# A change to a kernel

A Trainium2 kernel in Tile. Each change is traced through the code before it is run; then its result is given, and at the end why.

## The inputs

From the reference program:

~~~python
D_MODEL = 1024
BATCH = 1
SEQ = 512
DEPTH = 2
HEAD_DIM = 64
D_MIX = D_MODEL
DN_HEADS = 6
DN_WIDTH = DN_HEADS * HEAD_DIM
FX_HEADS = 6
FX_WIDTH = FX_HEADS * HEAD_DIM
POOL_GROUPS = 4
POOL_WIDTH = D_MIX - DN_WIDTH - FX_WIDTH
POOL_GROUP_DIM = POOL_WIDTH // POOL_GROUPS
POOL_WINDOWS = (2, 4, 8, 16)
CONV_WIDTH = 4
DN_CHUNK = 64
FX_BLOCK = 128
D_FF = 2816
N_EXPERTS = 8
TOP_K = 2
D_FF_EXPERT = 1536
N_DENSE = (DEPTH + 1) // 2
N_MOE = DEPTH // 2
EPS = 1e-6
N_IN = 4 * DN_WIDTH + 2 * DN_HEADS + 3 * FX_WIDTH + FX_HEADS + POOL_WIDTH
F32 = jnp.float32
DEPTH_2 = 1
CHUNK = 64
N_MEM = 256
A_HEADS = 8
A_HEAD_DIM = 64
A_WIDTH = A_HEADS * A_HEAD_DIM
DECAY_LORA = 64
AAA_LORA = 64
GATE_LORA = 128
LNX_EPS = 64e-5
B_BLOCKS = 8
B_WIDTH = 512
B_BLOCK_DIM = B_WIDTH // B_BLOCKS
B_CONV = 4
LRU_C = 8.0
X_HEADS = 4
X_HEAD_DIM = D_MODEL // X_HEADS
FFN_CONV = 3
NORM_EPS = 1e-6
RWKV_COLS = 3 * A_WIDTH + DECAY_LORA + AAA_LORA + GATE_LORA
_drawn_inputs = setup_inputs
def setup_inputs(seed=0):
    out = dict(first_inputs(seed))
    for name, value in second_inputs(seed + 1).items():
        if name != "x":
            out[name + "_2"] = value
    return out
def setup_inputs(seed=0):
    import zlib
    import numpy as np
    out = dict(_drawn_inputs(seed))
    spreads = {}
    factors = {'fx_qnorm': 3.849,
     'fx_knorm': 3.444,
     'b_in_2': 2.725,
     'k_k_2': 8.0,
     'k_a_2': 3.254,
     'lnx_g_2': 4.09,
     'lnx_b_2': 8.0,
     'conv_b_b_2': 3.892,
     'b_rg_a_2': 8.0,
     'b_rg_x_2': 8.0,
     'norm_x_g_2': 8.0,
     'norm_mem_g_2': 7.849,
     'ffn_conv_b_2': 33.618,
     'norm_ffn_g_2': 8.0}
    for name, (base, spread) in spreads.items():
        noise = np.random.default_rng([zlib.crc32(name.encode()), seed]).standard_normal(out[name].shape)
        drawn = base * np.exp(spread * noise) if base else spread * noise
        out[name] = __import__('jax').numpy.asarray(drawn.astype(out[name].dtype))
    for name, factor in factors.items():
        out[name] = (out[name] * factor).astype(out[name].dtype)
    return out
~~~

## The kernel

This version passes the check below. Parts that the changes do not touch are left out, as marked.

~~~python
import math
import numpy as np
from contextlib import ExitStack
import concourse.bass as bass
import concourse.tile as tile
import concourse.bacc as bacc
from concourse import mybir
from concourse.bass_utils import run_bass_kernel_spmd
F32 = mybir.dt.float32
F32R = mybir.dt.float32r
I32 = mybir.dt.int32
U32 = mybir.dt.uint32
# ... lines 13 to 17 left out
D, T, NM = 1024, 512, 256
DFF, DFE, NE = 2816, 1536, 8
# ... lines 20 to 162 left out
class Fibers:
# ... lines 164 to 176 left out
    def add(self, gen, rank=0):
# ... lines 178 to 188 left out
    def _ready(self, f):
# ... lines 190 to 192 left out
        if isinstance(w, str):
# ... lines 194 to 196 left out
    def run(self):
        while self.q:
            r = [(self._ready(f), f) for f in self.q]
            r = [(t, f) for t, f in r if t is not None]
# ... lines 201 to 210 left out
            if isinstance(f[3], str):
                self.banks[f[3]].remove(min(self.banks[f[3]]))
            try:
                w = next(f[2])
                f[3] = w if isinstance(w, (Event, str)) else self.t + w
            except StopIteration:
                self.q.remove(f)
class Tensor:
    def __init__(self, nc):
        self.nc, self.F = nc, None
    def _cost(self, r, c=4):
        n = int(np.prod(r.shape[1:]))
        if self.F:
            k = r.shape[0]
# ... lines 225 to 232 left out
class Net:
    def __init__(self, tc, es, A, po):
        self.tc, self.nc, self.A, self.po = tc, tc.nc, A, po
        self.pe = Tensor(tc.nc)
        self.F = Fibers({})
        pool = lambda n, b, **k: es.enter_context(tc.tile_pool(name=n, bufs=b, **k))
        self.C = pool("c", 1)
        self.W = pool("w", 2)
        self.P = pool("p", 2, space=PSUM)
        self.D = pool("d", 1, space=DRAM)
        nc = self.nc
        self.cst = self.C.tile([128, CA.shape[1]], F32, name="cst")
        nc.scalar.dma_start(self.cst, A["consts"])
        self.epst = {}
        self.H, self.P2 = None, es
    def load_x(self, src, eng=None, mark=None):
        self.X = []
        for c in range(8):
            x = self.t("X", "h")
            i = (eng or self.nc.sync).dma_start(x, src[:, c])
            if mark is not None:
                self.after(i, mark)
            self.X.append(x)
    def spill_x(self):
        d = self.D.tile([128, 8, T], F32, name="xd", tag="xd", bufs=2)
        for c in range(8):
            self.nc.scalar.dma_start(d[:, c], self.X[c])
        return d
    def after(self, later, earlier):
        self.tc.add_manual_dep(later.ins, earlier.ins.name,
                               mybir.DependencyInfo(mybir.DependencyClass.NoSync, mybir.DependencyReason.DATA),
                               reason="order")
    def const(self, n):
        o, w = CO[n]
        return self.cst[:, o:o + w]
    def p(self, n, c=None):
        o, w = self.po[n]
        return self.par[:, o:o + w] if c is None else self.par[:, o + c:o + c + 1]
    def bias(self, v):
        if v not in self.epst:
            t = self.C.tile([128, 1], F32, name=f"eps{len(self.epst)}")
            self.nc.vector.memset(t, v)
            self.epst[v] = t
        return self.epst[v]
    def scope(self, bufs):
        self.BUFS = bufs
        es = ExitStack()
        self.M = es.enter_context(self.tc.tile_pool(name="m", bufs=1, reuse_waits="tile"))
        if bufs is not self.BM:
            a = self.A["params2" if bufs is self.B2 else "params1"]
            self.par = self.M.tile([128, a.shape[1]], F32, name="par")
            self.nc.scalar.dma_start(self.par, a)
        return es
    B1 = {"x": 16, "fxt": 3, "h": 16, "z": 8, "t": 5, "u": 3, "g": 4, "q": 3, "k2": 9, "B": 2}
    BM = {"h": 12, "t": 3, "u": 3, "rw": 8, "wh": 3, "wl": 2, "xa": 2, "xb": 2, "xh": 2, "xl": 2, "xs": 2,
          "hid": 2, "sg": 2, "hs": 2, "th": 1, "tl": 1, "tsec": 1, "y": 2, "ys": 1}
    B2 = {"x": 16, "h": 12, "t": 5, "u": 3, "q": 6, "MQ": 4, "G": 4, "SV": 1}
    def t(self, name, tag="t", shape=(128, T), dt=F32, bufs=None):
        p = self.H if self.H is not None and tag == "h" else self.M
        return p.tile(list(shape), dt, name=name, tag=tag, bufs=bufs or self.BUFS.get(tag, 1))
    def sm(self, name, n):
        return self.M.tile([128, n], F32, name=name, tag="s_" + name, bufs=1)
    def ps(self, name="pm", shape=(128, T)):
        return self.P.tile(list(shape), F32, name=name, tag=name, bufs={"pm": 2, "pf": 3, "px": 3}[name])
    def split(self, src, name, tag="x", scale=None):
        nc = self.nc
        hi = self.t(name + "h", tag, dt=F32R)
        lo = self.t(name + "l", {"h": "z"}.get(tag, tag), dt=F32R)
        if scale is None:
            nc.scalar.activation(hi, src, AF.Copy)
            nc.vector.tensor_tensor(lo, src, hi.bitcast(F32), op=ALU.subtract)
        else:
            nc.scalar.activation(hi, src, AF.Copy, scale=scale)
            nc.vector.scalar_tensor_tensor(lo, src, scale, hi.bitcast(F32), op0=ALU.mult, op1=ALU.subtract)
        return hi, lo
    def split2(self, src, hi, lo):
        self.mark = self.nc.scalar.activation(hi, src, AF.Copy)
        self.lomark = self.nc.vector.tensor_tensor(lo, src, hi.bitcast(F32), op=ALU.subtract)
        return hi, lo
    def hid_tiles(self, n):
        if "SV" not in self.BUFS:
            return [(self.t("hidh", "h", dt=F32R), self.t("hidl", "z", dt=F32R)) for _ in range(n)]
        lo = self.t("hidl", "SV", (128, 8, T), F32R)
        hi = [self.t("hidh", "G", (128, 4, T), F32R) for _ in range(2)]
        return [(hi[k // 4][:, k % 4], lo[:, k]) for k in range(n)]
    def wload(self, src, dims, eng=None, tag=None, mark=None):
# ... lines 319 to 321 left out
        hi = self.W.tile([128, 1024], F32R, name="whi")[:, :n]
        i = nc.sync.dma_start(raw, src)
        if mark is not None:
            self.after(i, mark)
        nc.scalar.activation(hi, raw, AF.Copy)
        lo = self.W.tile([128, 1024], F32R, name="wlo")[:, :n]
        (eng or nc.vector).tensor_tensor(lo, raw, hi.bitcast(F32), op=ALU.subtract)
# ... lines 329 to 332 left out
        return r(hi), r(lo)
    def acc(self, ps, ops, first=True, last=True, skip=False):
        n = len(ops)
        for j, (l, r) in enumerate(ops):
            self.pe.matmul(ps, l, r, start=first and j == 0, stop=last and j == n - 1,
                                  skip_group_check=skip)
    def mm3(self, ps, trip, first=True, last=True):
        ops = []
        for (wh, wl, ah, al) in trip:
            ops += [(wh, ah), (wh, al), (wl, ah)]
        self.acc(ps, ops, first, last)
    def lin(self, ps, w, acts, first=True, last=True):
        self.mm3(ps, [(w[0][:, k], w[1][:, k], a[0], a[1]) for k, a in enumerate(acts)], first, last)
    def norm_split(self, g, eng=None):
        acts = [self.split(self.X[c], "xs", "x", g[:, c:c + 1]) for c in range(8)]
        return acts, self.squares(eng)
    def rstd(self, acc, n=D, eps=EPS, tag="pm"):
        return now(self.rstd_(acc, n, eps, tag))
    def rstd_(self, acc, n=D, eps=EPS, tag="px", done=lambda r: None, rtag="R"):
        nc = self.nc
        w = acc.shape[-1] // 128
        yield tag
        ps = self.ps(tag)
        for i in range(w):
            self.pe.matmul(ps[:, i:i + 1], acc[:, 128 * i:128 * i + 128], self.const("ones")[:, 0:1],
                           start=True, stop=True)
        r = self.C.tile([128, 4], F32, name="rtm", tag="rtm", bufs=2)[:, :w]
        nc.scalar.activation(r, ps[:, :w], AF.Sqrt, scale=1.0 / n, bias=self.bias(eps))
# ... lines 361 to 371 left out
        R = self.t("Rbc", rtag)[:, :128 * w]
        nc.scalar.activation(R, pb, AF.Copy)
        self.F.rel(tag, 1.0)
        return R, r
    def tinv(self, nj, B):
# ... lines 377 to 382 left out
        for j in range(nj):
            for r in B.halves:
                o = Dp[r, :, 8 * j:8 * j + 8].rearrange("p x u -> p u x")
                nc.vector.scalar_tensor_tensor(o, B(j, r, slice(0, 8), slice(32, 64)), c32("msk")[r],
                                               B(j, r, slice(0, 8), slice(0, 32)), op0=ALU.mult, op1=ALU.add)
# ... lines 388 to 391 left out
        nc.gpsimd.memset(bass.AP(tensor=Tl.tensor, offset=Tl.offset, ap=[list(Tl.ap[0]), [33, 32]]), 1.0)
        lv = lambda a, off, dims: bass.AP(tensor=a.tensor, offset=a.offset + off, ap=[list(a.ap[0])] + dims)
        for i in range(1, 16):
            pr = self.t("ipr")[:, :2 * i * i].rearrange("p (t k j) -> p t k j", t=2, k=i)
            A_ = lv(Lt, i * 32, [[528, 2], [0, i], [1, i]])
            T_ = lv(Tl, 0, [[528, 2], [1, i], [32, i]])
# ... lines 398 to 406 left out
        F = self.F
# ... lines 408 to 465 left out
    def tok_T(self, src, shift=0):
# ... lines 467 to 480 left out
        nc.scalar.activation(e, ab, AF.Exp, scale=-1.0)
# ... lines 482 to 490 left out
    def tm_group(self, src, kb, w, acts, outs, shared=False, eng=None):
        nb = 8 // kb
        for b in range(nb):
            hi, lo = self.wload(src[b], (kb, w), eng)
            for n in range(len(outs)):
                ns = slice(128 * n, 128 * n + 128)
                ops = []
                for kk in range(kb):
                    ah, al = acts[kb * b + kk]
                    ops += [(ah[:, ns], hi[:, kk]), (ah[:, ns], lo[:, kk]), (al[:, ns], hi[:, kk])]
                self.acc(outs[n], ops, b == 0 and not (shared and n % 2), b == nb - 1, shared)
# ... lines 502 to 515 left out
    def glin(self, ps, w, acts, first=True, last=True):
        n = len(acts)
        for k, a in enumerate(acts):
            self.mm3(ps, [(w[0][:, k], w[1][:, k], a[0], a[1])], first and k == 0, last and k == n - 1)
            yield 0
    def mixer(self, l, xd=None, moe=False):
        nc, A, L = self.nc, self.A, f"L{l}."
        F = self.F = self.pe.F = Fibers({"pm": 2, "pf": 3, "px": 3})
        on, done, rel = F.event, F.set, F.rel
        wq, wfv, wfx = A[f"wq{l}"], A[f"wfv{l}"], A[f"wfx{l}"]
# ... lines 526 to 528 left out
        specs += [(self.flat(wq[m]), (8, 128), pool) for m in order]
        specs += [(self.flat(wfx[j, b]), (4, 256), pool) for j in range(3) for b in range(2)]
        specs += [(self.flat(wq[m]), (8, 128), pool) for m in (12, 13, 9, 10, 11)]
        specs += [(self.flat(A[f"wo_a{l}"][m]), (3, 128)) for m in range(8)]
        specs += [(self.flat(A[f"wo_b{l}"][m]), (5, 128)) for m in range(8)]
        if moe:
            specs += self.mem_specs()
        get = self.stream(specs)
        if xd is not None:
            self.load_x(xd)
        acts, acc = self.norm_split(self.p(L + "n1"), nc.gpsimd)
        if xd is None:
            xd = self.spill_x()
        ident, bones, tri64 = self.const("ident"), self.const("bones"), self.const("tri64")
        g = {}
        cx = lambda a: a.rearrange("p (c x) -> p c x", c=8)
        tt, ts, stt, act = (nc.vector.tensor_tensor, nc.vector.tensor_scalar, nc.vector.scalar_tensor_tensor,
                            nc.scalar.activation)
        s24 = lambda n: self.sm(n, 24).rearrange("p (j c) -> p j c", j=3)
        bc = lambda a: a[:, :, None].to_broadcast([128, 8, 64])
        bx = lambda a: a[:, None, :].to_broadcast([128, 8, 64])
        fv = self.t("fv", "fv", (128, 4, 384))
        gt = self.sm("gt", 72).rearrange("p (n g) -> p n g", n=4)
        rk, br, ekd, lst, hb, nbe, qe, ssk, oss = (s24(n) for n in ("rk", "br", "ekd", "lst", "hb", "nbe", "qe", "ssk",
                                                                   "oss"))
        ssqt = self.sm("ssqt", 24).rearrange("p (j n h) -> p j n h", j=3, n=4)
        nck = self.sm("nck", 24).rearrange("p (n h) -> p n h", n=4)
        fg = self.sm("fg", 2)
        ts(fg[:, 0:1], self.p(L + "fq"), 0.125, None, op0=ALU.mult)
        nc.vector.memset(fg[64:128, 0:1], 1.0)
        nc.vector.tensor_copy(fg[:, 1:2], self.p(L + "fk"))
        hon = self.sm("hon", 1)
        ts(hon, self.p(L + "on"), 0.5, None, op0=ALU.mult)
        idr, car = self.causal_r()
        tri_x = self.state_tri()
        kF, KB, Q, kT, qd = ([None] * 3 for _ in range(5))
        MQ = {}
        BV = self.t("BV", "B", (128, 3, 8, 64))
        oT = self.t("oT", "B", (128, 3, 8, 64))
        xt, fo, zs, py, dn = [None] * 3, [None] * 3, [], [], []
        def silu2(y, out, tag="t"):
            th = self.t("th", tag)
            act(th, y, AF.Tanh, scale=0.5)
            if len(out.shape) == 3:
                th, y = cx(th), cx(y)
            stt(out, th, 1.0, y, op0=ALU.add, op1=ALU.mult)
        def conv(m, ps, out):
            raw, y = self.t("raw"), self.t("cy")
            tt(raw, ps, g["R"], op=ALU.mult)
            act(y, raw, AF.Copy, scale=self.p(L + "cv3", m))
            for s in range(1, 4):
                stt(y[:, s:], raw[:, :T - s], self.p(L + f"cv{3 - s}", m), y[:, s:], op0=ALU.mult, op1=ALU.add)
            silu2(y, out)
        def rstd():
            yield on("acc")
# ... lines 584 to 586 left out
            g["R"], _ = yield from self.rstd_(acc, done=got)
            done(1.0, "R")
        def dense():
# ... lines 590 to 613 left out
            for j in range(3):
# ... lines 615 to 623 left out
                for n in range(4):
# ... lines 625 to 628 left out
                    sq = self.t("fsq")[:, :256].rearrange("p (s h d) -> p s h d", s=2, h=2)
# ... lines 630 to 661 left out
            for j, y in enumerate(py):
                yield "pm"
                po = self.ps("pm")
# ... lines 665 to 743 left out
        def keys():
            for j in range(3):
# ... lines 746 to 750 left out
                sq = self.t("hsq")
# ... lines 752 to 782 left out
        def qnorm(j):
            yield on("c", j)
            sq = self.t("hsq")
# ... lines 786 to 851 left out
        def scan():
# ... lines 853 to 914 left out
            for j in range(3):
                sq = self.t("hsq")
# ... lines 917 to 956 left out
        def attend(k):
            for u in range(k, 24, 3):
# ... lines 959 to 966 left out
                N = 128 * (i + 1)
# ... lines 968 to 1007 left out
    def tm(self, kb, get, acts, outs, shared=False, at=lambda b, n: None):
        nb = 8 // kb
        for b in range(nb):
            hi, lo = get()
            for n in range(len(outs)):
                ns = slice(128 * n, 128 * n + 128)
                at(b, n)
                for kk in range(kb):
                    ah, al = acts[kb * b + kk]
                    first, last = b == 0 and kk == 0 and not (shared and n % 2), b == nb - 1 and kk == kb - 1
# ... lines 1018 to 1063 left out
    def ffn(self, gu, dns, g, groups, act=None, out=None):
        nc = self.nc
        acts, acc = self.norm_split(g)
        R = None
        for gi, (a, b) in enumerate(groups):
            hid = []
            hs = self.hid_tiles(b - a)
            for f in range(a, b):
                pp = []
                for s in range(2):
# ... lines 1074 to 1077 left out
                    if R is None:
                        R, _ = self.rstd(acc)
# ... lines 1080 to 1089 left out
    def closing(self, dn, hid, out):
        nc, g, H = self.nc, self.p("B.nfin"), T // 2
        add = nc.vector.tensor_tensor
        def norm(hs, acc):
# ... lines 1094 to 1104 left out
            R = self.ps("px")[:, :H]
# ... lines 1106 to 1110 left out
        def weights(m):
            if m < 2:
                return self.wload(self.flat(dn[m]), (n, 128))
            raw, hi = self.t("raw", "MQ", (128, 1024))[:, :128 * n], self.t("dwh", "q", (128, 1024), F32R)[:, :128 * n]
            nc.sync.dma_start(raw, self.flat(dn[m]))
            nc.scalar.activation(hi, raw, AF.Copy)
            lo = []
            for a, b in ((0, 4), (4, n)):
                s, p = slice(128 * a, 128 * b), self.t("dwl", "x", dt=F32R)[:, :128 * (b - a)]
                self.after(nc.vector.tensor_tensor(p, raw[:, s], hi[:, s].bitcast(F32), op=ALU.subtract), self.lomark)
                lo += [p[:, 128 * k:128 * k + 128] for k in range(b - a)]
            return [hi[:, 128 * k:128 * k + 128] for k in range(n)], lo
        prev, n, W = None, len(hid), []
        for h in range(2):
            hs = slice(H * h, H * h + H)
            acc = self.t("nacc")[:, :H]
            for m in range(8):
# ... lines 1128 to 1130 left out
                ps = self.ps("pm")[:, :H]
                self.mm3(ps, [(wh[k], wl[k], a[:, hs], b[:, hs]) for k, (a, b) in enumerate(hid)])
                x = self.X[m][:, hs]
                add(x, x, ps, op=ALU.add)
                if m == 0:
                    nc.scalar.activation(acc, x, AF.Square)
                else:
                    sq = self.t("nsq")[:, :H]
                    nc.scalar.activation(sq, x, AF.Square)
                    add(acc, acc, sq, op=ALU.add)
                if m == 2 and prev:
                    norm(*prev)
            prev = hs, acc
        norm(*prev)
    def mix2(self, xd=None):
        nc, A = self.nc, self.A
        F = self.F = self.pe.F = Fibers({"pm": 2, "pf": 3, "px": 3, "q": 6})
# ... lines 1148 to 1156 left out
        for kind, m in plan:
            if kind == "wb":
                specs += [(self.flat(A["b_wb"][i]), (4, 128)) for i in m]
            elif kind == "out":
                specs += [(self.flat(A["b_wa"][i]), (4, 128)) for i in range(8)]
                specs += [(self.flat(A["b_mo"][i]), (8, 128)) for i in range(8)]
            else:
                specs.append((self.flat(A["b_wi"][m]), (8, 128), None if kind == "x" else pool))
        get = self.stream(specs)
        if xd is not None:
            self.load_x(xd)
        acts, acc = self.norm_split(self.p("B.n1") if xd is not None else self.gain)
        if xd is None:
            xd = self.spill_x()
        st = {}
        cx = lambda a: a.rearrange("p (c x) -> p c x", c=8)
        hv = (slice(0, 64), slice(64, 128))
        stt, ts, tt, act = (nc.vector.scalar_tensor_tensor, nc.vector.tensor_scalar, nc.vector.tensor_tensor,
                            nc.scalar.activation)
        M_, A_, S_ = ALU.mult, ALU.add, ALU.subtract
        mm = self.pe.matmul
        small, used = self.M.tile([128, 144], F32, name="b2small", bufs=1), [0]
# ... lines 1179 to 1182 left out
        ts(omu, self.p("B.mu"), -1.0, 1.0, op0=M_, op1=A_)
        tt(mub, self.p("B.mu"), self.p("B.bi")[:, 0:14], op=M_)
        hw0, ha0, hka, oka, hga, hgx = (pc(n, 4) for n in ("hw0", "ha0", "hka", "oka", "hga", "hgx"))
        for o, n in ((hw0, "w0"), (ha0, "a0"), (hka, "ka"), (hga, "ga"), (hgx, "gx")):
            ts(o, self.p("B." + n), 0.5, None, op0=M_)
        ts(oka, hka, -1.0, 1.0, op0=M_, op1=A_)
        hbi = pc("hbi", 16)
        ts(hbi, self.p("B.bi")[:, 22:38], 0.5, None, op0=M_)
        c1, mc1, cb2 = pc("c1", 4), pc("mc1", 4), pc("cb2", 4)
        ts(c1, self.p("B.lam"), -1.0, None, op0=M_)
        spl = self.softplus(c1, 4, "lr")
        ts(c1, spl, 4.0, None, op0=M_)
        ts(mc1, spl, -4.0, None, op0=M_)
        tt(cb2, self.p("B.cw3"), self.p("B.bi")[:, 14:18], op=M_)
        tt(cb2, cb2, self.p("B.cb"), op=A_)
        LC = pc("LC", 32).rearrange("p (j c) -> p j c", j=4)
        rg = self.t("rg", "lw", (128, 2, 4, 64))
        nc.scalar.dma_start(rg, A["b_rg"])
        lora = self.t("lora", "lora")
        nc.scalar.dma_start(lora, A["b_lora"][:, 0])
# ... lines 1203 to 1210 left out
        def rstd():
            yield 14.0
            st["R"], _ = yield from self.rstd_(acc)
# ... lines 1214 to 1363 left out
        SV = self.t("SV", "SV", (128, 8, 2, 4, 64))
        for h in range(2):
            nc.gpsimd.memset(SV[hv[h], 0, h], 0.0)
        def keys():
            yield "pf"
            ssq = self.ps("pf")
            for j in range(4):
                yield on("k", j)
                sq = self.t("ksq")
# ... lines 1373 to 1484 left out
        def scan():
# ... lines 1486 to 1547 left out
            sq = []
# ... lines 1549 to 1594 left out
    def route(self, g, at, chunk=None):
# ... lines 1596 to 1602 left out
        acc = self.t("nacc")
        yield "px"
        ps = self.ps("px")
        for c in range(8):
            yield at(c)
            if c:
                sq = self.t("nsq")
                act(sq, self.X[c], AF.Square)
                nc.gpsimd.tensor_tensor(acc, acc, sq, op=ALU.add)
            else:
                act(acc, self.X[c], AF.Square)
            self.pe.matmul(ps[0:8], gr[:, c], self.X[c], start=c == 0, stop=c == 7)
# ... lines 1615 to 1625 left out
        def sm(*dims):
            w = int(np.prod(dims))
            used[0] += w
            a = sb[:, used[0] - w:used[0]]
            return a if len(dims) == 1 else a.rearrange("p (a b) -> p a b", a=dims[0]) if len(dims) == 2 else \
                a.rearrange("p (a b c) -> p a b c", a=dims[0], b=dims[1])
        self.rsm = sm
        lg, ls, sel, gates, mx = sm(4, 8), sm(4, 8), sm(4, 8), sm(4, 8), sm(4)
# ... lines 1634 to 1640 left out
        tt(gt, o8(lg), b8(lg), op=ALU.is_gt)
# ... lines 1642 to 1646 left out
        for n in range(4):
            self.pe.matmul(pt[:, 32 + n:33 + n], acc[:, 128 * n:128 * n + 128], self.const("ones")[:, 0:1],
                           start=True, stop=True)
        r = self.C.tile([128, 4], F32, name="rtm", tag="rtm", bufs=2)
        act(r, pt[:, 32:36], AF.Sqrt, scale=1.0 / D, bias=self.bias(EPS))
# ... lines 1652 to 1656 left out
        tt(gates, ls, mx[:, :, None].to_broadcast([128, 4, 8]), op=ALU.subtract)
        act(gates, gates, AF.Exp)
        tt(gates, gates, sel, op=ALU.mult)
        nc.vector.tensor_reduce(mx, gates, axis=AX, op=ALU.add)
        nc.vector.reciprocal(mx, mx)
        tt(gates, gates, mx[:, :, None].to_broadcast([128, 4, 8]), op=ALU.mult)
        return sel, gates, r, acc
    def moe_init(self):
        o, w = self.po["B.n1"]
        self.gain = self.C.tile([128, w], F32, name="gain")
        self.nc.gpsimd.dma_start(self.gain, self.A["params2"][:, o:o + w])
# ... lines 1668 to 1673 stand in the diff
    def squares(self, eng=None):
        nc = self.nc
        acc = self.t("nacc")
        nc.scalar.activation(acc, self.X[0], AF.Square)
        for c in range(1, 8):
            sq = self.t("nsq")
            nc.scalar.activation(sq, self.X[c], AF.Square)
            (eng or nc.vector).tensor_tensor(acc, acc, sq, op=ALU.add)
        return acc
    def dispatch(self):
        nc, F = self.nc, self.F
        tt, ts = nc.vector.tensor_tensor, nc.vector.tensor_scalar
        M_ = ALU.mult
        g = self.p("L1.n2")
        self.xg = []
        def chunk(c):
            x = self.t("xg", "h")
            ts(x, self.X[c], g[:, c:c + 1], None, op0=M_)
            self.xg.append(x)
            F.set(0.6, "xg", c)
        sel, gates, r, _ = yield from self.route(g, lambda c: F.event("X", c), chunk)
        self.hrms = r
        sm, rp = self.rsm, self.rp
        pre, tot, fl = sm(4, 8), sm(8), sm(2)
# ... lines 1698 to 1704 left out
        pst = pr[:, 32:40]
# ... lines 1706 to 1708 left out
        self.pe.matmul(pst, self.const("ones"), tot, start=True, stop=True)
        st = sm(3, 4, 8)
        tt(st[:, 0], pr, sel, op=ALU.subtract)
# ... lines 1712 to 1716 left out
        cnt, m, pk, ok = sm(4, 8), sm(4, 8), sm(3, 4, 8), sm(2, 4)
        nc.vector.tensor_reduce(cnt, big, axis=AX, op=ALU.add)
        at = self.t("slots", "u")[:, :CAP]
        nc.scalar.dma_start(at, self.A["slots"])
        oh, tid = [], []
        for k in range(2):
            ts(m, cnt, float(k), None, op0=ALU.is_equal)
# ... lines 1724 to 1726 left out
            tid.append(sm(4, 8))
            tt(tid[k], m, self.const("tok")[:, :, None].to_broadcast([128, 4, 8]), op=M_)
            oh.append(self.t("oh", "B", (128, 4, CAP)))
# ... lines 1730 to 1740 left out
        nc.vector.tensor_copy(self.tokens[0:32, 1], pi[0:32, 8:16])
        F.rel("px", 0.5)
        ts(ok, rp[:, :, 0], float(CAP), None, op0=ALU.is_lt)
        tt(ok, rp[:, :, 1], ok, op=M_)
        nc.vector.tensor_copy(self.slot, ok)
# ... lines 1746 to 1751 stand in the diff
            yield F.event("xg", c)
        yield F.event("mr")
        for n in range(4):
            hT = self.t("hTM", "q", (128, D)) if n < 3 else self.t("hTM", "fv", (128, 4, 384)).rearrange("p a b -> p (a b)")[:, :D]
            for b in range(2):
# ... lines 1757 to 1761 left out
                self.nc.scalar.activation(hT[:, 512 * b:512 * b + 512], ps, AF.Copy, scale=self.hrms[:, n:n + 1])
# ... lines 1763 to 1765 left out
    def mem_specs(self):
        return [(self.flat(self.A["b_ck"][m]), (8, 128), None, "fxt") for m in range(8)]
    def mem_split(self, start, tags, per, norm=False):
        nc, self.macts = self.nc, []
        add = nc.gpsimd.tensor_tensor
        yield start
        if norm:
            self.mg = self.C.tile([128, 10], F32, name="mg")
            nc.vector.tensor_copy(self.mg[:, 0:8], self.p("M.nm"))
        g = self.mg
        acc = self.macc = self.t("macc")[:, :NM] if norm else None
        for c in range(0, 8, 2):
            mt = self.t("mem", "u", (128, 2, NM))
            nc.gpsimd.dma_start(mt, self.A["mem"][:, c:c + 2])
            if c % per == 0:
                hi, lo = (self.t("ms" + t, t, (128, per, NM), F32R) for t in tags)
            for k in range(2):
                h, l, q = hi[:, (c + k) % per], lo[:, (c + k) % per], g[:, c + k:c + k + 1]
                nc.scalar.activation(h, mt[:, k], AF.Copy, scale=q)
                nc.vector.scalar_tensor_tensor(l, mt[:, k], q, h.bitcast(F32), op0=ALU.mult, op1=ALU.subtract)
                self.macts.append((h, l))
            if norm:
                sq = self.t("msq", "u", (128, 2, NM))
                nc.scalar.activation(sq, mt, AF.Square)
                add(acc, acc if c else sq[:, 0], sq[:, 0] if c else sq[:, 1], op=ALU.add)
                if c:
                    add(acc, acc, sq[:, 1], op=ALU.add)
# ... lines 1793 to 1808 left out
    def mem_v(self, get):
        self.vm = self.D.tile([128, 2, D], F32, name="vm")
        for hf in range(2):
            pv = [self.ps("pm") for _ in range(2)]
            now(self.tm(2, get, self.macts, pv))
            for n in range(2):
                v = self.t("mV", "u")
                self.nc.scalar.activation(v, pv[n], AF.Copy, scale=self.mg[:, 8 + n:9 + n])
                self.nc.scalar.dma_start(self.vm[:, n, 512 * hf:512 * hf + 512], v)
            yield
    FEW = 4
    def moe(self, xin):
        nc, A = self.nc, self.A
        ident = self.const("ident")
        tt, ts, act = nc.vector.tensor_tensor, nc.vector.tensor_scalar, nc.scalar.activation
# ... lines 1824 to 1831 left out
        def turn(x):
            xa, xb = x
            hi, lo = (self.t(n, n, (128, 8, 128), F32R) for n in ("xh", "xl"))
            xs = self.t("xs", "xs", (128, 8, 32))
            for b in range(2):
# ... lines 1837 to 1839 left out
                act(hi[:, 4 * b:4 * b + 4], ps, AF.Copy)
                tt(lo[:, 4 * b:4 * b + 4], ps, hi[:, 4 * b:4 * b + 4].bitcast(F32), op=ALU.subtract)
# ... lines 1842 to 1845 left out
            return hi, lo, xs
        def weights(src, n):
            raw = self.t("raw", "rw", (128, 1536))[:, :n]
            hi, lo = (self.t(k, k, (128, 1536), F32R)[:, :n] for k in ("wh", "wl"))
            nc.sync.dma_start(raw, src)
            self.wmark = act(hi, raw, AF.Copy)
            tt(lo, raw, hi.bitcast(F32), op=ALU.subtract)
            return raw, hi, lo
        def block(ps, a, w, n, first, last):
            (ah, al, _), (_, hi, lo) = a, w
            for b, p in enumerate(ps):
                s = slice(n * b, n * b + n)
# ... lines 1858 to 1871 stand in the diff
            pu = [self.ps("pf")[:, :384] for _ in range(2)]
            sec = self.ps("pf")[:, :384]
            todo = []
            for k in range(8):
                w = weights(A["s_gu"][e, half, k], 1536)
# ... lines 1877 to 1883 stand in the diff
            for b in range(2):
                sg = self.t("msg", "sg", (128, 384))
                act(sg, pg[b], AF.Silu)
                tt(hid[:, b], pu[b], sg, op=M_)
            hs, sg = self.t("hs", "hs", (128, 384)), self.t("msg", "sg", (128, 384))
            act(sg[64:128], sec[0:64], AF.Silu)
            tt(hs[64:128], sec[64:128], sg[64:128], op=M_)
            return hid, hs
        def turn_hid(h, half, T_):
            hid, hs = h
            th, tl, tsec = T_
            for b in range(2):
# ... lines 1896 to 1899 left out
                act(th[:, s], ps, AF.Copy)
                tt(tl[:, s], ps, th[:, s].bitcast(F32), op=ALU.subtract)
# ... lines 1902 to 1904 left out
            nc.vector.tensor_copy(tsec[:, half].rearrange("p b c s -> p c b s"),
                                  ps.rearrange("p c (b s) -> p c b s", b=2))
        def hid_T():
            return (self.t("th", "th", (128, 12, 128), F32R), self.t("tl", "tl", (128, 12, 128), F32R),
                    self.t("tsec", "tsec", (128, 2, 2, 3, 32)))
        def down(e, T_, at=None):
            th, tl, tsec = T_
            ts_ = tsec.rearrange("p h b c s -> p (h b c) s")
            py, sec = [self.ps("px") for _ in range(2)], self.ps("px")[:, :256]
            todo = []
            for f in range(12):
                w = weights(A["s_dn"][e, f], D)
# ... lines 1917 to 1923 stand in the diff
            act(y[:, 0:512], py[0], AF.Copy)
            nc.vector.tensor_copy(y[:, 512:D], py[1])
            nc.vector.tensor_copy(ys, sec)
            nc.scalar.dma_start(self.ye[e * CAP:e * CAP + 128], y)
            for b in range(4):
                nc.scalar.dma_start(self.ye[e * CAP + 128:e * CAP + 160, 256 * b:256 * b + 256],
                                    ys[32 * b:32 * b + 32])
        def gather(k, n, y):
            nc.gpsimd.indirect_dma_start(out=y, out_offset=None, in_=self.ye[:(NE - 1 + k) * CAP],
# ... lines 1933 to 1935 left out
        for e in range(NE):
            last = T_
            ha = gu(e, 0, x, {4: lambda: turn_hid(hb, 1, last)} if e else None)
            if e:
                down(e - 1, last)
            if e == 2:
                self.load_x(xin, nc.gpsimd, self.wmark)
            T_ = hid_T()
            def more():
                if e + 1 < NE:
# ... lines 1946 to 1948 left out
            if e + 2 < NE:
                nxt = fetch(e + 2)
            if e == NE - 1:
# ... lines 1952 to 1957 left out
        for n in range(4):
            act(ya[n], ya[n], AF.Copy, scale=rp[:, 0, 2, n:n + 1])
        get = None
        def values():
            nonlocal get
            get = self.stream([(self.flat(A["b_cv"][hf, b]), (2, 512)) for hf in range(2) for b in range(4)],
                              self.wmark)
        down(NE - 1, T_, {8: values})
# ... lines 1966 to 1980 left out
    def moe_dense(self, g):
        nc, A = self.nc, self.A
        sel, gates, _, acc = now(self.route(g, lambda c: 0))
        R, _ = self.rstd(acc)
        acts = []
# ... lines 1986 to 2024 left out
    def cross(self):
        nc, A = self.nc, self.A
# ... lines 2027 to 2032 left out
        acts, acc = self.norm_split(self.p("B.nx"))
        R, qs = None, []
        qa = self.t("cq", "SV", (128, 8, T))
        for m in range(8):
# ... lines 2037 to 2039 left out
            if R is None:
                R, _ = self.rstd(acc)
# ... lines 2042 to 2070 left out
    def ffn2(self, out=None):
        nc, A = self.nc, self.A
        def act(f, pg, pu, R):
# ... lines 2074 to 2076 left out
            for s in range(1, 3):
                nc.vector.scalar_tensor_tensor(y[:, s:], pr[:, :T - s], self.p(f"B.fw{2 - s}", f), y[:, s:],
# ... lines 2079 to 2084 left out
        self.ffn(A["b_gu"], [A[f"b_dn{k}"] for k in range(3)], self.p("B.nf"), FG, act, out)
def prep(i):
# ... lines 2087 to 2093 left out
    arr["consts"], arr["params1"], arr["params2"] = CA, pk.done(), pk2.done()
    return arr, {**pk.off, **pk2.off}
def program(N, parts, x, out):
    A, nc, tc = N.A, N.nc, N.tc
    b1 = [p for p in parts if p in ("m0", "f0", "m1")]
    b2 = [p for p in parts if p in ("r", "c", "g", "n")]
    src = x
    if "e1" in parts:
        N.moe_init()
    if b1:
        with N.scope(N.B1):
            if b1[0][0] == "f":
                N.load_x(src)
            for p in b1:
                if p[0] == "m":
                    N.mixer(int(p[1]), src if p == b1[0] else None, p == "m1" and "e1" in parts)
                else:
                    N.ffn(A["f_gu"], [A[f"f_dn{g}"] for g in range(3)], N.p("L0.n2"), FG)
            src = N.spill_x()
    def tail(xd, load):
        with N.scope(N.B2):
            if load and b2[0] != "r":
                N.load_x(xd)
            for p in b2:
                {"r": lambda: N.mix2(xd if load else None), "c": N.cross,
                 "g": lambda: N.ffn2(out if "n" in b2 else None), "n": lambda: None}[p]()
            if b2[-1] != "n":
                store()
    def store():
        for c in range(8):
            nc.sync.dma_start(out[:, c], N.X[c])
    def home():
        es = ExitStack()
        N.H = es.enter_context(tc.tile_pool(name="hx", bufs=1, reuse_waits="tile"))
        return es
    with home():
        if "e1" in parts:
            with N.scope(N.BM):
                N.moe(src)
            with tc.high_priority():
                full = nc.values_load(N.flag[0:1, 0:1], min_val=0, max_val=1)
        if b2:
            tail(src, "e1" not in parts)
        elif "e1" in parts:
            store()
        else:
            nc.sync.dma_start(out, src)
    if "e1" in parts:
        with tc.If(full > 0):
            N.H = None
            with N.scope(N.B1):
                N.load_x(src)
                N.moe_dense(N.p("L1.n2"))
                src = N.spill_x()
                if not b2:
                    store()
            if b2:
                with home():
                    tail(src, True)
PARTS = ("m0", "f0", "m1", "e1", "r", "c", "g", "n")
def kernel(**inputs):
# ... lines 2155 to 2157 left out
    A = {n: nc.dram_tensor(f"in_{n}_dram", a.shape, mybir.dt.from_np(a.dtype), kind="ExternalInput").ap()
         for n, a in arr.items()}
    out = nc.dram_tensor("out_0_dram", [128, 8, T], F32, kind="ExternalOutput").ap()
    with tile.TileContext(nc) as tc, ExitStack() as es:
        program(Net(tc, es, A, off), PARTS, A["x"], out)
# ... lines 2163 to 2166 left out
~~~

## The check

Each version is built for the chip and then run in the instruction-level simulator with its race detector on. The run must end, and the outputs must be finite and agree with the reference within bounds. A version can fail by a data race, a semaphore race, a deadlock, NaN or inf, wrong values, a read of memory that it has not written, or a refusal by the build. The simulator fills memory that was never written with NaN and refuses most reads of bytes that still belong to an earlier tile. Tile gives a tile its slot at its first write; tiles of one tag take their slots in the order in which the code first writes them, while other ready work may be reordered; a deadlock over slots is found when the kernel is built. The race detector takes semaphore waits and drains, with what follows from them, as order. Queue order serves between TensorE's matmuls and transposes, except in the row-tile case below; on another engine it does not order a compute instruction's write after an earlier compute instruction's read, whatever the distance. It also counts as data races, when nothing orders them, two engines on one PSUM bank and 32-partition quadrant, reads included; two matmuls from different row tiles of one tiling mode into one bank and quadrant; and two Pool instructions in which different Q7 cores both read or both write the same 16 partitions, the cores being counted from each operand's start partition. A wait on an engine's compute instruction covers its earlier compute instructions. Most reads of SBUF or PSUM bytes last written under another tensor's name are refused, padding included.

## Change 1, to the kernel above

~~~diff
--- before.py
+++ after.py
@@ -1668,6 +1668,7 @@
         self.hd = self.D.tile([T, D], F32, name="hd")
         self.ye = self.D.tile([NE * CAP, D], F32, name="ye")
         self.flag = self.C.tile([1, 1], I32, name="flag")
+        self.many = self.C.tile([1, NE], I32, name="many")
         self.slot = self.C.tile([128, 2, 4], I32, name="slot")
         self.tokens = self.C.tile([128, 2, 8], I32, name="tokens")
         self.rp = self.C.tile([128, 2, 3, 4], F32, name="rp")
@@ -1746,6 +1747,9 @@
         nc.vector.tensor_reduce(fl[:, 0:1], pst, axis=AX, op=ALU.max)
         ts(fl[:, 1:2], fl[:, 0:1], float(CAP), None, op0=ALU.is_gt)
         nc.vector.tensor_copy(self.flag, fl[0:1, 1:2])
+        over = sm(8)
+        ts(over, pst, 128.0, None, op0=ALU.is_gt)
+        nc.vector.tensor_copy(self.many, over[0:1])
     def rows(self):
         F = self.F
         for c in range(8):
@@ -1858,14 +1862,20 @@
                 self.pe.matmul(p, ah, hi[:, s], start=first, stop=False)
                 self.pe.matmul(p, ah, lo[:, s], start=False, stop=False)
                 self.pe.matmul(p, al, hi[:, s], start=False, stop=last)
-        def few(sec, todo, first, last):
+        PE = mybir.EngineType.PE
+        _, many = nc.values_load_multi_w_load_instructions(self.many[0:1, :], [PE], min_val=0, max_val=1)
+        def few(e, sec, todo, first, last):
+            for arm in self.tc.Switch({PE: many[e]}, 2):
+                if arm:
+                    few_rows(sec, todo, first, last)
+            todo.clear()
+        def few_rows(sec, todo, first, last):
             for i, (as_, raw) in enumerate(todo):
                 q = raw.shape[1] // 4
                 for b in range(4):
                     self.pe.matmul(sec[32 * b:32 * b + 32], as_, raw[:, q * b:q * b + q],
                                    start=first and i == 0, stop=last and i == len(todo) - 1,
                                    tile_position=(0, 32 * b), skip_group_check=True)
-            todo.clear()
         def gu(e, half, x, at=None):
             hi, lo, xs = x
             pg = [self.ps("pm")[:, :384] for _ in range(2)]
@@ -1877,7 +1887,7 @@
                 block(pg + pu, (hi[:, k], lo[:, k], xs[:, k]), w, 384, k == 0, k == 7)
                 todo.append((xs[:, k], w[0]))
                 if k % self.FEW == self.FEW - 1:
-                    few(sec, todo, k < self.FEW, k == 7)
+                    few(e, sec, todo, k < self.FEW, k == 7)
                 if at and k in at:
                     at[k]()
             hid = self.t("hid", "hid", (128, 2, 384))
@@ -1917,7 +1927,7 @@
                 block(py, (th[:, f], tl[:, f], ts_[:, f]), w, 512, f == 0, f == 11)
                 todo.append((ts_[:, f], w[0]))
                 if f % self.FEW == self.FEW - 1:
-                    few(sec, todo, f < self.FEW, f == 11)
+                    few(e, sec, todo, f < self.FEW, f == 11)
                 if at and f in at:
                     at[f]()
             y, ys = self.t("y", "y", (128, D)), self.t("ys", "ys", (128, 256))
~~~

### Trace

1. Hunks in order.
 - `moe_init`: a new SBUF tile `many`, [1, 8] int32, in the one-buffer pool C.
 - End of `dispatch`: `over = sm(8)` is a [128, 8] slice of the route scratch. VectorE compares PSUM `pst` with 128 and copies row 0 into `many`.
 - In `moe`: the eight flags are loaded into PE registers. `few` gains the argument `e` and wraps the old loop, now `few_rows`, in a two-way `tc.Switch`. `todo.clear()` moves out to `few`.
 - `gu` and `down`: the calls pass `e`. The PSUM tile at stake is `sec`, tag "pf" (3 slots) in `gu` and tag "px" (3 slots) in `down`.

2. The flag arithmetic. `self.pe.matmul(pst, self.const("ones"), tot, start=True, stop=True)` puts expert totals in every partition of `pst`, [128, 8]. The passing code takes their maximum and compares it with `CAP`, so these are token counts per expert. `ts(over, pst, 128.0, None, op0=ALU.is_gt)` yields 1.0 or 0.0. VectorE may read fp32 PSUM, with one PSUM input here. `tensor_copy(self.many, over[0:1])` converts [1, 8] to int32, the same form as the existing `self.flag` copy. Operands are legal.

3. Is `pst` still alive at the new read? It belongs to `pr`, already read two lines earlier by `tensor_reduce(fl[:, 0:1], pst, ...)`. `F.rel("px", 0.5)` before it is bookkeeping of the fiber model. Tile releases a tile only after all its accessors, so one more reader extends the life up to that reader. No unordered access arises.

4. Does `sm(8)` fit in `sb`? The allocation line of `sb` is left out, so the width cannot be formed. A verdict cannot rest on it. Eight more columns could overrun a tightly sized tile, which stays a small chance of a build failure.

5. Who writes `many` before the register load? `dispatch` does, by the copy above, for all eight elements `many[0:1, :]`. Tile orders the load after the write through the tile, and `min_val=0, max_val=1` matches the values. The load names only PE, and the switch carries only PE, so the other engines do not branch. The two arms hold only TensorE matmuls in arm 1 and nothing in arm 0.

6. Do the raw weights survive until the switch? `todo` gathers `w[0]` for `FEW = 4` trips, and "rw" has 8 slots in `BM`. For k = 0..3, four raw tiles are held, then consumed at k = 3; k = 4..7 repeats. In `down`, f = 3, 7, 11 flush. `todo` is cleared on the Python side outside the arm, after the arms are traced, so arm 1 sees the four entries. Even if the loop visits arm 0 first, the clear comes after both. This closes.

7. Accumulation flags when the arm is taken. For one `e` the flag is constant, so k = 3 and k = 7 flushes both run or both do not. `start=first and i == 0` opens at the first flush in each column tile's quadrant, and `stop` ends at the last. The four column tiles (0, 32b) write different quadrants of the bank, so no row-tile conflict exists. With the flag 1, the result is that of the passing code.

8. What when the flag is 0? Then PE skips both flushes in `gu` and all three in `down`. Who else writes `sec`? In `gu`, `block(pg + pu, ...)` writes only the four main accumulators. `sec = self.ps("pf")[:, :384]` is written nowhere but in `few_rows`. Nothing clears it: no memset is in the diff, and the lines printed around it show none.

9. Are its readers conditional too? `act(sg[64:128], sec[0:64], AF.Silu)` and `tt(hs[64:128], sec[64:128], sg[64:128], op=M_)` stand in `gu` after the loop with no switch. In `down`, `nc.vector.tensor_copy(ys, sec)` is likewise unconditional, followed by the DMA of `ys` into `ye`. So a skipped expert has ScalarE and VectorE read a PSUM tile to which this tile's name never wrote.

10. Does the skip occur with these inputs? Each of 512 tokens selects 2 experts, so the eight counts sum to 1024, a mean of exactly 128. All eight counts cannot exceed 128, because that needs at least 8 × 129 = 1032. At least one expert therefore has a flag of 0 whatever the drawn values are. The only remaining case would be a hidden change to the counts, and the overflow branch does not help, as `N.moe(src)` runs before `full` is tested.

11. What do the bytes hold? Tag "pf" rotates over 3 slots. The mixer used "pf" banks, and each `gu` takes two `pu` tiles and one `sec`, so the slot of a skipped `sec` holds an earlier tile's data: mixer output or a previous expert's accumulators. Were it untouched, it would hold the NaN fill. Either way the run meets a read of bytes that this tile never wrote. The intent was evidently that rows past 128 are unused for such an expert, but the reads precede any row selection.

12. Could the build stop earlier? `sec` gets its slot at a first write traced inside an arm while its readers are outside. The Trainium skill does not say how a switch treats that; Tile traces arm 1's accesses, so a writer exists at build time and the missing write is seen only at run time. The dependency is satisfied by the end of the switch, so no wait on a skipped increment is visible in the printed lines. A build refusal or a hang remains possible but unproven.

13. Weighing. The certain fault is the unconditional read of an unwritten `sec` for at least one expert, met first in `gu` at the Silu on `sec[0:64]`. NaN or wrong rows would be later effects of the same read. Scratch overflow and the builder's handling of the switch are the lesser risks. The forecast is a refused read of memory that the skipped arm left unwritten.

Verdict before the run: it reads memory that it has not written, or goes out of bounds (chance of passing: 6 in 100).

### Result

The version read memory that it had not written, or went out of bounds.

~~~text
RuntimeError: Attempt to read data for psum tensor pf_9878 (id: 398) accessed memory that's potentially conflicting with
  - pf_8895 (line 296, 
~~~

## Trying a fix

Step 9 found it: `gu` reads `sec` unconditionally though arm 0 writes nothing there. So pf_9878 is most likely that `sec`, and pf_8895, allocated at the same `ps` line 296, the earlier tile still owning the bytes. The message is cut after that line number.

~~~diff
--- before.py
+++ after.py
@@ -1866,7 +1866,10 @@
         _, many = nc.values_load_multi_w_load_instructions(self.many[0:1, :], [PE], min_val=0, max_val=1)
         def few(e, sec, todo, first, last):
+            if first:
+                few_rows(sec, todo[:1], True, False)
+                del todo[0]
             for arm in self.tc.Switch({PE: many[e]}, 2):
                 if arm:
-                    few_rows(sec, todo, first, last)
+                    few_rows(sec, todo, False, last)
             todo.clear()
         def few_rows(sec, todo, first, last):
~~~

Four unconditional matmuls per `sec`, one per column tile, now write all its 128 partitions and every column read, in `gu` and `down` alike. Arm 1 adds the remaining products in the old order; arm 0 leaves finite partial sums in rows that an expert with at most 128 tokens does not use. No tile is added. Risks are the group left without `stop` in arm 0, and waits or races around skipped matmuls that the first error hid. Chance of passing: 75 in 100.

The patched version passed the check.

The run confirms that an unconditional write of `sec` cures the refused read, and that the group left without `stop` in arm 0 passes here; the patched version was not run on a chip. It gives up a part of the skip: a skipped expert still runs 4 of 32 matmuls per `sec` in `gu` and 4 of 48 in `down`. No run tested the `down` side alone. That the rows past 128 are unused for a skipped expert was guessed from left-out gather lines; the patch still leaves only partial sums there, so it rests on that guess, which the passing run supports for these inputs alone.

## Why change 1 failed

The deciding rule is the checker's, stated under "The check" and applied by the message: most reads of bytes last written under another tensor's name are refused, and these reads of `sec` are among them. Before the change, the matmuls that write `sec` ran for every expert, so each reader found bytes written under its own tile's name.

On a chip the read would return stale data without error, since PSUM data persists. Whether those rows past 128 reach an output depends on gather lines left out, so harm is unclear.

The trace in hindsight. Steps 8 to 10 decided it, and they hold. Step 3 is false in "already read two lines earlier": the `tensor_reduce` stands four lines before the new `ts`. Its conclusion is unaffected.

Left-out lines or guesses carry step 2's totals (how `tot` is formed), step 11's "mixer output" in the slot and its remark on unused rows. Step 4's scratch doubt and step 12's doubt about the build or a hang are settled: the kernel was built and ran to this read, and the patched version, which keeps the `Switch` and `over = sm(8)`, ran to its end. The unwritten read in `down`, `nc.vector.tensor_copy(ys, sec)`, was named in step 9; the patched version writes that tile too, through the same `few`.

To carry over. When a change puts the only writes of some bytes of a tile under a runtime condition, check that every reader of those bytes is under the same condition or that an unconditional write fills them first. Where such a write leaves other values than the skipped work would, check also that no output depends on them. Test from the input sizes whether the skipped case must occur.
